# A change to a kernel

A Trainium2 kernel in raw Bass. Each change is traced through the code before it is run; then its result is given, and at the end why.

## The inputs

From the reference program:

~~~python
D_MODEL = 1024
BATCH = 1
SEQ = 128
DEPTH = 2
DEC_BATCH = 1
DEC_SEQ = 256
PAST_LEN = 128
GRID_W = 64
HA = 4
DHA = 64
A_W = HA * 2 * DHA
POOL_WINDOWS = (2, 4, 8, 16)
POOL_G = 4
POOL_GC = 128
POOL_W = POOL_G * POOL_GC
HC = 8
KVC = 2
REPC = HC // KVC
DHC = 64
WINDOW = 128
C_W = HC * DHC
N_BRANCH = 3
BRANCH_W = 512
QBLK = 128
SPLITS = (A_W, A_W, A_W, POOL_W, C_W, KVC * DHC, KVC * DHC)
IN_W = sum(SPLITS)
ROPE_BASE = 10000.0
ROT_HALF = 32
D_FF = 2816
N_EXP = 8
TOP_K = 2
D_FF_E = 1408
N_DENSE = (DEPTH + 1) // 2
N_MOE = DEPTH // 2
EPS = 1e-6
NEG_INF = -1e30
kernel_name = "hybrid_diffusion_prefix_step"
F32 = jnp.float32
_drawn_inputs = setup_inputs
def setup_inputs(seed: int = 0) -> dict:
    key = jax.random.key(seed)
    ks = iter(jax.random.split(key, 40))
    def nrm(shape, scale=1.0):
        return jax.random.normal(next(ks), shape, F32) * scale
    def gain(shape):
        return 1.0 + nrm(shape, 0.05)
    D = D_MODEL
    return {
        "x_prompt": nrm((BATCH, SEQ, D)),
        "x_sample": nrm((DEC_BATCH, DEC_SEQ, D)),
        "cache_diff_k": nrm((DEC_BATCH, DEPTH, PAST_LEN, HA, 2, DHA)),
        "cache_diff_v": nrm((DEC_BATCH, DEPTH, PAST_LEN, HA, 2 * DHA)),
        "cache_win_k": nrm((DEC_BATCH, DEPTH, PAST_LEN, KVC, DHC)),
        "cache_win_v": nrm((DEC_BATCH, DEPTH, PAST_LEN, KVC, DHC)),
        "c": nrm((DEC_BATCH, D)),
        "c_ctx": nrm((D,)),
        "w_ada": nrm((DEPTH, D, 6 * D), 0.5 * D ** -0.5),
        "b_ada": nrm((DEPTH, 6 * D), 0.01),
        "norm1_g": gain((DEPTH, D)),
        "norm2_g": gain((DEPTH, D)),
        "w_in": nrm((DEPTH, D, IN_W), D ** -0.5),
        "w_gate": nrm((DEPTH, D, N_BRANCH * D), D ** -0.5),
        "lam_p": nrm((DEPTH, 4, DHA), 0.1),
        "subln_g": gain((DEPTH, 2 * DHA)),
        "w_pool": nrm((DEPTH, POOL_G, POOL_GC, POOL_GC), POOL_GC ** -0.5),
        "pool_scale": gain((DEPTH, POOL_W)),
        "sink": nrm((DEPTH, HC), 0.5),
        "w_branch": nrm((DEPTH, N_BRANCH, BRANCH_W, D), BRANCH_W ** -0.5),
        "w_out": nrm((DEPTH, D, D), D ** -0.5),
        "w_ff_gate": nrm((N_DENSE, D, D_FF), D ** -0.5),
        "w_ff_up": nrm((N_DENSE, D, D_FF), D ** -0.5),
        "w_ff_down": nrm((N_DENSE, D_FF, D), D_FF ** -0.5),
        "w_router": nrm((N_MOE, D, N_EXP), D ** -0.5),
        "w_ex_gate": nrm((N_MOE, N_EXP, D, D_FF_E), D ** -0.5),
        "w_ex_up": nrm((N_MOE, N_EXP, D, D_FF_E), D ** -0.5),
        "w_ex_down": nrm((N_MOE, N_EXP, D_FF_E, D), D_FF_E ** -0.5),
        "final_g": gain((D,)),
    }
def setup_inputs(seed=0):
    import zlib
    import numpy as np
    out = dict(_drawn_inputs(seed))
    spreads = {}
    factors = {'cache_win_k': 3.122,
     'cache_win_v': 3.073,
     'b_ada': 2.898,
     'subln_g': 4.454,
     'pool_scale': 4.079,
     'sink': 22.681,
     'norm2_g': 2.674}
    for name, (base, spread) in spreads.items():
        noise = np.random.default_rng([zlib.crc32(name.encode()), seed]).standard_normal(out[name].shape)
        drawn = base * np.exp(spread * noise) if base else spread * noise
        out[name] = __import__('jax').numpy.asarray(drawn.astype(out[name].dtype))
    for name, factor in factors.items():
        out[name] = (out[name] * factor).astype(out[name].dtype)
    return out
~~~

## The kernel

This version passes the check below. Parts that the changes do not touch are left out, as marked.

~~~python
import math
from contextlib import ExitStack
import numpy as np
import concourse.bass as bass
from concourse import mybir
F32 = mybir.dt.float32
F32R = mybir.dt.float32r
ALU = mybir.AluOpType
ACT = mybir.ActivationFunctionType
X = mybir.AxisListType.X
P = 128
D = 1024
KD = D // P
DEPTH = 2
BLK = 3
T = BLK * P
GRID_W = 64
HA, DHA = 4, 64
HC, KVC, DHC = 8, 2, 64
WINDOWS = (2, 4, 8, 16)
EPS = 1e-6
NEG = -1e30
A_COLS = HA * 2 * DHA
IN_W = 3 * A_COLS + 512 + HC * DHC + 2 * KVC * DHC
D_FF = 2816
F_U = 1408
KF = F_U // P
N_EXP = 8
N_HALF = D_FF // F_U
RING = 3
SLOT = 16 * P
N_WIN = IN_W // 256
ORDER = (1, 0, 2)
N_MIX = N_WIN + 3 * 6 + 4
GU = KF
DOWN = ((0, 1), (2, 3), (4, 5), (6, 7), (8,), (9,), (10,))
UNIT = GU + len(DOWN)
assert N_MIX % RING == 0 and UNIT % RING == 0
BASE = (0, N_MIX + N_HALF * UNIT)
STAGED = (0, 1, 2, 3, 8, 9, 10)
WIN_INC = N_WIN + 1
KV_SLOTS = (2, 3, 4, 5, 10)
N_TR = len(STAGED) + 1
N_ADA = 6 * D // P
ADA_RING = 2
R_BADA, R_N1, R_N2, R_PS, R_SUB, R_C, R_CTX, R_FIN, R_END = 0, 48, 56, 64, 68, 69, 77, 85, 93
# ... lines 47 to 50 left out
    def mean_minus_self(n, w):
        m = np.zeros((n, n), np.float32)
        for t in range(n):
            lo, hi = max(t - w // 2, 0), min(t + w - w // 2, n)
            m[lo:hi, t] = np.float32(1.0) / np.float32(hi - lo)
            m[t, t] -= 1.0
        return m
# ... lines 58 to 77 left out
C_MASK, C_ROPE, C_TRI, C_POOL = 128, 384, 512, 576
POOL_COLS = 4 * (T + 2 * P)
def prefix_step_kernel(nc, a, outs, const):
    y_prompt, y_sample, new_dk, new_dv, new_wk, new_wv = outs
    ctx = ExitStack()
    with ctx:
        top = [(nc.sbuf_base + 31) // 32 * 32]
        sb_end = nc.sbuf_base + nc.sbuf_bytes_remaining
        def at(name, cols, offset, dt=F32, shape=None):
            return nc.alloc_sbuf_tensor_at(name, [P] + list(shape or [cols]), dt, offset=offset)
        def place(name, shape, dt=F32):
            n = int(np.prod(shape)) * 4
            t = nc.alloc_sbuf_tensor_at(name, [P] + list(shape), dt, offset=top[0])
            top[0] += (n + 31) // 32 * 32
            return t
        def sem(name):
            return ctx.enter_context(nc.semaphore(name))
        raw = place("raw", [RING, SLOT])
        whi = place("whi", [RING, SLOT], F32R)
        wlo = place("wlo", [RING, SLOT], F32R)
        ada = place("ada", [ADA_RING, KD, P])
# ... lines 99 to 115 left out
        cols = place("cols", [DEPTH, R_END])
        silc = place("silc", [2, KD])
        mods = place("mods", [DEPTH, N_ADA, 2])
# ... lines 119 to 162 left out
        ps = ctx.enter_context(nc.psum_tensor("ps", [P, 8, 512], F32))
        def pair(g):
            return ps[:, 2 * g:2 * g + 2, 0:T]
        raw_in = [sem(f"raw_in{j}") for j in range(RING)]
        hi_done, lo_done, mm_done = sem("hi_done"), sem("lo_done"), sem("mm_done")
        ada_in = [sem(f"ada_in{j}") for j in range(ADA_RING)]
        ada_used, ada_read = sem("ada_used"), sem("ada_read")
# ... lines 170 to 191 left out
        n_init = 3 + 8 * DEPTH + 2
        def gate_slot(l, o, half, j):
            return BASE[l] + N_WIN + 6 * o + 3 * half + j
        def branch_slot(l, o, half):
            return gate_slot(l, o, half, 2)
        def out_slot(l, j):
            return BASE[l] + N_WIN + 18 + j
        def wide_slots(l):
            return [gate_slot(l, o, half, j) for o in range(3) for half in range(2) for j in range(2)] + [
                out_slot(l, j) for j in range(4)]
        PER_WIDE = N_ADA // len(wide_slots(0))
        def ada_ps(l, j):
            bank = 7 if l == 0 else 2 * (wide_slots(0)[j // PER_WIDE] % 2)
            return ps[:, bank, 384 + 2 * j:386 + 2 * j]
        def raw_wait(eng, n, more=0):
            eng.wait_ge(raw_in[n % RING], more + 32 * (n // RING + 1))
        block = ctx.enter_context(nc.Block())
        @block.sync
        def _(sp):
            def halves(n, dst, src, axis_cols=None):
                if n >= RING:
                    sp.wait_ge(lo_done, n - RING + 1)
                for i in range(2):
                    sp.dma_start(dst[i], src[i]).then_inc(raw_in[n % RING], 16)
            def k_by_cols(n, w, k, c0, width):
                d = raw[:, n % RING, 0:k * width].rearrange("p (k c) -> p k c", k=k)
                s = w.rearrange("(k p) c -> p k c", p=P)[:, :, c0:c0 + width]
                halves(n, [d[:, 0:k // 2], d[:, k // 2:k]], [s[:, 0:k // 2], s[:, k // 2:k]])
            sp.dma_start(cst[:, :], const[:, 0:C_POOL]).then_inc(init_in, 16)
            sp.dma_start(xtok[:, 0, :], a["x_prompt"][0]).then_inc(init_in, 16)
            sp.dma_start(xtok[:, 1:3, :], a["x_sample"][0].rearrange("(b p) d -> p b d", p=P)).then_inc(init_in, 16)
            for l in range(DEPTH):
                for r, src in ((R_BADA, a["b_ada"][l]), (R_N1, a["norm1_g"][l]), (R_N2, a["norm2_g"][l]),
                               (R_PS, a["pool_scale"][l]), (R_SUB, a["subln_g"][l]), (R_C, a["c"][0]),
                               (R_CTX, a["c_ctx"]), (R_FIN, a["final_g"])):
                    rows = src.shape[0] // P
                    sp.dma_start(vrows[r:r + rows, l, :], src.rearrange("(r c) -> r c", c=P)).then_inc(init_in, 16)
            sp.dma_start(lamrow[:, :, :].rearrange("p a b c -> p (a b c)"),
                         a["lam_p"].rearrange("(o l) r d -> o (l r d)", o=1).to_broadcast([P, DEPTH * 4 * DHA])
                         ).then_inc(init_in, 16)
            sp.dma_start(sinkr[:, :, :].rearrange("p l h -> p (l h)"),
                         a["sink"].rearrange("(o l) h -> o (l h)", o=1).to_broadcast([P, DEPTH * HC])
                         ).then_inc(init_in, 16)
            for l in range(DEPTH):
                for s in range(N_WIN):
                    k_by_cols(BASE[l] + s, a["w_in"][l], KD, 256 * s, 256)
                for o, br in enumerate(ORDER):
                    for half in range(2):
                        for j in range(2):
                            k_by_cols(gate_slot(l, o, half, j), a["w_gate"][l], KD,
                                      br * D + 512 * half + 256 * j, 256)
                        k_by_cols(branch_slot(l, o, half), a["w_branch"][l, br], 4, 512 * half, 512)
                for j in range(4):
                    k_by_cols(out_slot(l, j), a["w_out"][l], KD, 256 * j, 256)
                n0 = BASE[l] + N_MIX
                with sp.Fori(0, N_HALF if l == 0 else N_EXP) as u:
                    if l == 0:
                        wg = a["w_ff_gate"][0][:, bass.ds(u * F_U, F_U)]
                        wu = a["w_ff_up"][0][:, bass.ds(u * F_U, F_U)]
                        wd = a["w_ff_down"][0][bass.ds(u * F_U, F_U), :]
                    else:
                        wg, wu, wd = (a[f"w_ex_{x}"][0, bass.ds(u, 1)].rearrange("e k c -> (e k) c")
                                      for x in ("gate", "up", "down"))
                    wg, wu, wd = (w.rearrange("(k p) c -> p k c", p=P) for w in (wg, wu, wd))
                    for s in range(UNIT):
                        j = s % RING
                        sp.wait_ge(lo_done, u * UNIT + (n0 + s - RING + 1))
                        if s < GU:
                            d = raw[:, j, :].rearrange("p (w k c) -> p w k c", w=2, k=KD)
                            pieces = [(d[:, 0], wg[:, :, s * P:(s + 1) * P]), (d[:, 1], wu[:, :, s * P:(s + 1) * P])]
                        else:
                            f = DOWN[s - GU]
                            d = raw[:, j, 0:len(f) * D].rearrange("p (k c) -> p k c", c=D)
                            h = D // 2
                            pieces = [(d[:, :, i * h:(i + 1) * h], wd[:, f[0]:f[-1] + 1, i * h:(i + 1) * h])
                                      for i in range(2)]
                        for dst, src in pieces:
                            sp.dma_start(dst, src).then_inc(raw_in[j], 16)
        @block.gpsimd
        def _(pool):
            pool.memset(epsc[:, :], EPS)
            pool.memset(ones[:, :], 1.0).then_inc(ones_set, 1)
            def ada_loads(l):
                w = a["w_ada"][l].rearrange("(k p) c -> p k c", p=P)
                for j in range(N_ADA):
                    n = l * N_ADA + j
                    if n >= ADA_RING:
                        pool.wait_ge(ada_used, n - ADA_RING + 1)
                    pool.dma_start(ada[:, n % ADA_RING], w[:, :, j * P:(j + 1) * P]).then_inc(ada_in[n % ADA_RING], 16)
            def layer_loads(l):
                if l == 0:
                    pool.wait_ge(v_ev, 2)
                    pool.wait_ge(lam_done, DEPTH)
                else:
                    pool.wait_ge(merge_done, 6 * l)
                ck = a["cache_win_k"][0, l].rearrange("t g d -> t (g d)")
                pool.dma_start(ctxk[:, 0:512], a["cache_diff_k"][0, l].rearrange("t h m d -> t (h m d)")).then_inc(layer_in[l], 16)
                for i in range(2):
                    for g in range(2):
                        pool.dma_start(ctxk[:, 512 + g * 128 + i * 64:512 + g * 128 + i * 64 + 64],
                                       ck[:, g * 64:(g + 1) * 64]).then_inc(layer_in[l], 16)
                pool.dma_start(ctxv[:, 0:512], a["cache_diff_v"][0, l].rearrange("t h e -> t (h e)")).then_inc(layer_in[l], 16)
                pool.dma_start(ctxv[:, 512:640], a["cache_win_v"][0, l].rearrange("t g d -> t (g d)")).then_inc(layer_in[l], 16)
                pool.dma_start(wpool[:, :, :], a["w_pool"][l].rearrange("g c e -> c g e")).then_inc(layer_in[l], 16)
                pool.wait_ge(h_ready, 2 * l + 1)
                pool.dma_start(poolm[:, :, :].rearrange("p g c -> p (g c)"), const[:, C_POOL:C_POOL + POOL_COLS]).then_inc(poolm_in, 16)
            ada_loads(0)
            layer_loads(0)
            pool.dma_start(wrout[:, :, :], a["w_router"][0].rearrange("(k p) e -> p k e", p=P)).then_inc(wrout_in, 16)
            ada_loads(1)
            pool.wait_ge(unit_done, 1 + N_HALF)
            layer_loads(1)
        @block.tensor
        def _(pe):
            def mm3(out, s, m, first, last, **kw):
                pe.matmul(out, s[0], m[0], start=first, stop=False, **kw)
                pe.matmul(out, s[0], m[1], start=False, stop=False, **kw)
                return pe.matmul(out, s[1], m[0], start=False, stop=last, **kw)
            def slot(n, k):
                return [w[:, n % RING, :].rearrange("p (k c) -> p k c", k=k) for w in (whi, wlo)]
            def ada_chunk(l, j):
                n = l * N_ADA + j
                pe.wait_ge(ada_in[n % ADA_RING], 16 * (n // ADA_RING + 1))
                for k in range(KD):
                    mm = pe.matmul(ada_ps(l, j), ada[:, n % ADA_RING, k, :], silc[:, :, k],
                                   start=(k == 0), stop=(k == KD - 1))
                mm.then_inc(ada_used, 1)
            def sum_squares(i):
                pe.wait_ge(sq_done, i + 1)
                for k in range(KD):
                    mm = pe.matmul(ps[:, 6, 0:T], ones[:, :], macc[:, k, :], start=(k == 0), stop=(k == KD - 1))
                mm.then_inc(ssq_done, 1)
            def rot_transposes(l, ti):
                r = N_TR * l + ti
                pe.wait_ge(rope_done, len(STAGED) * l + ti + 1)
                if r >= 1:
                    pe.wait_ge(tr_evac, r)
                for c in range(2):
                    for b in range(BLK):
                        src = kcd[:, b, c * P:(c + 1) * P] if ti == 6 else stage[:, ti % 2, b, c * P:(c + 1) * P]
                        mm = pe.transpose(ps[:, 4 + c, b * P:(b + 1) * P], src, ident)
                mm.then_inc(tr_done, 1)
# ... lines 334 to 393 left out
                def transposes(i):
                    t, m = i // per, i % per
                    if m == 0:
                        pe.wait_ge(p_done, st0 + t + 1)
                    if it0 + i >= 2:
                        pe.wait_ge(pt_evac, it0 + i - 1)
                    for kb in range(1 if t % 3 == 0 else 3):
                        mm = pe.transpose(ps[:, 4 + (it0 + i) % 2, kb * P:(kb + 1) * P],
                                          ebuf[:, t % 2, m, kb * P:(kb + 1) * P], ident)
                    mm.then_inc(tp_done, 1)
# ... lines 404 to 429 left out
                if kind == 0:
                    pe.wait_ge(osq_done, l + 1)
                    for h in range(4):
                        mm = pe.matmul(ps[:, h, 0:T], ones[:, :], osq[:, h, :], start=True, stop=True)
                    mm.then_inc(oss_done, 1)
            def wide(l, n, w, x):
                if l == 0:
                    i = wide_slots(0).index(n)
                    for j in range(PER_WIDE * i, PER_WIDE * (i + 1)):
                        ada_chunk(1, j)
                for j in range(2):
                    for k in range(KD):
                        mm = mm3(ps[:, 2 * (n % 2) + j, 0:T], [y[:, k, j * P:(j + 1) * P] for y in w],
                                 [y[:, k, :] for y in x], k == 0, k == KD - 1)
                mm.then_inc(mm_done, 1)
            def branch(l, o):
                for half in range(2):
                    i = 6 * l + 2 * o + half
                    for j in range(2):
                        n = gate_slot(l, o, half, j)
# ... lines 450 to 466 left out
            def out_projection(l):
                pe.wait_ge(merged_ready, l + 1)
                pe.wait_ge(gate_evac, 12 * (l + 1))
                for j in range(4):
                    n = out_slot(l, j)
                    pe.wait_ge(lo_done, n + 1)
                    if j >= 2:
                        pe.wait_ge(out_evac, 4 * l + j - 1)
                    wide(l, n, slot(n, KD), (hhi, hlo))
# ... lines 476 to 491 left out
            def units(l):
                n0 = BASE[l] + N_MIX
                h0 = 0 if l == 0 else N_HALF * GU
                u0 = 1 + (0 if l == 0 else N_HALF)
                pe.wait_ge(h_ready, 2 * l + 2)
                pe.wait_ge(out_evac, 4 * (l + 1))
                with pe.Fori(0, N_HALF if l == 0 else N_EXP) as u:
                    for s in range(GU):
                        pe.wait_ge(lo_done, u * UNIT + (n0 + s + 1))
                        if s == 1:
                            pe.wait_ge(unit_done, u + u0)
                        if s >= 2:
                            pe.wait_ge(hid_done, u * GU + (h0 + s - 1))
                        w = [x[:, s % RING, :].rearrange("p (w k c) -> p w k c", w=2, k=KD) for x in (whi, wlo)]
                        for j in range(2):
                            for k in range(KD):
                                mm = mm3(ps[:, 2 * (s % 2) + j, 0:T], [y[:, j, k, :] for y in w],
                                         [y[:, k, :] for y in (hhi, hlo)], k == 0, k == KD - 1)
                        mm.then_inc(mm_done, 1)
                    for i, f in enumerate(DOWN):
                        s = GU + i
                        pe.wait_ge(lo_done, u * UNIT + (n0 + s + 1))
                        pe.wait_ge(hid_done, u * GU + (h0 + GU))
                        w = [x[:, s % RING, 0:len(f) * D].rearrange("p (k c) -> p k c", c=D) for x in (whi, wlo)]
                        for c, kf in enumerate(f):
                            for m in range(KD):
                                last = kf == KF - 1
                                st = [y[:, c, m * P:(m + 1) * P] for y in w]
                                mm3(ps[:, 2 + m // 2, (m % 2) * 256:(m % 2 + 1) * 256], st,
                                    [y[:, kf, P:T] for y in (hidhi, hidlo)], kf == 0 and m % 2 == 0, last,
                                    skip_group_check=True)
                                mm = mm3(ps[:, 6 + m // 4, (m % 4) * P:(m % 4 + 1) * P], st,
                                         [y[:, kf, 0:P] for y in (hidhi, hidlo)], kf == 0 and m % 4 == 0, last,
                                         skip_group_check=True)
                        mm.then_inc(mm_done, 1)
# ... lines 527 to 561 left out
        def _(act):
            copy = ACT.Copy
            def hi(n):
                raw_wait(act, n)
                if n >= RING:
                    act.wait_ge(mm_done, n - RING + 1)
                act.activation(whi[:, n % RING, :], raw[:, n % RING, :], copy).then_inc(hi_done, 1)
            def square(i):
                act.activation(macc[:, :, :], xT[:, :, :], ACT.Square).then_inc(sq_done, 1)
                act.wait_ge(ssq_done, i + 1)
                act.activation(rstd[:, :], ps[:, 6, 0:T], ACT.Sqrt, scale=1.0 / D, bias=epsc[:, 0:1]).then_inc(rms_done, 1)
            def modulate(i):
                act.wait_ge(xn_done, i + 1)
                l, which = i // 2, i % 2
                sh = (SH1, SH2)[which]
                for k in range(KD):
                    for v, t in ((0, slice(P, T)), (1, slice(0, P))):
                        act.activation(macc[:, k, t], macc[:, k, t], ACT.Identity,
                                       scale=amul[:, l, which, k, v:v + 1],
                                       bias=mods[:, l, sh + k, v:v + 1]).then_inc(chain_m, 1)
                act.wait_ge(chain_m, 16 * (i + 1))
                act.activation(hhi[:, :, :], macc[:, :, :], copy).then_inc(hf_done, 1)
            def input_evac(l, s):
                act.wait_ge(mm_done, BASE[l] + s + 1)
                g = s % 2
                src = ps[:, 2 * g:2 * g + 2, :].rearrange("p a c -> p (a c)")[:, 0:BLK * 256].rearrange(
                    "p (b c) -> p b c", b=BLK)
                kv = KV_SLOTS.index(s) if s in KV_SLOTS else None
                if s in STAGED:
                    ti = STAGED.index(s)
                    if ti >= 2:
                        act.wait_ge(tr_done, N_TR * l + ti - 1)
                    if ti == 4:
                        act.wait_ge(kv_out, 16 * (6 * l + 4))
                    if ti == 0 and l:
                        act.wait_ge(kv_out, 16 * 6 * l)
                    act.activation(stage[:, ti % 2], src, copy).then_inc(win_evac, 1)
                    if s == 10:
                        act.activation(vtok[:, :, 512:640], src[:, :, P:256], copy).then_inc(win_evac, 1)
                elif s < 6:
                    act.activation(vtok[:, :, (s - 4) * 256:(s - 3) * 256], src, copy).then_inc(win_evac, 1)
                else:
                    act.activation(utok[:, :, (s - 6) * 256:(s - 5) * 256], src, copy).then_inc(win_evac, 1)
                ev = WIN_INC * l + s + 1 + (s == 10)
                if kv is not None:
                    act.wait_ge(win_evac, ev)
                if s in (2, 3):
                    act.dma_start(new_dk[0, l].rearrange("t h m d -> t (h m d)")[:, (s - 2) * 256:(s - 1) * 256],
                                  stage[:, STAGED.index(s) % 2, 0, :]).then_inc(kv_out, 16)
                if s in (4, 5):
                    act.dma_start(new_dv[0, l].rearrange("t h e -> t (h e)")[:, (s - 4) * 256:(s - 3) * 256],
                                  vtok[:, 0, (s - 4) * 256:(s - 3) * 256]).then_inc(kv_out, 16)
                if s == 10:
                    act.dma_start(new_wk[0, l].rearrange("t g d -> t (g d)"), stage[:, 0, 0, 0:P]).then_inc(kv_out, 16)
                    act.dma_start(new_wv[0, l].rearrange("t g d -> t (g d)"), vtok[:, 0, 512:640]).then_inc(kv_out, 16)
            def turned_evac(l, ti):
                act.wait_ge(tr_done, N_TR * l + ti + 1)
                src = ps[:, 4:6, 0:T]
                if ti < 2:
                    act.activation(qTA[:, 2 * ti:2 * ti + 2, :], src, copy, scale=DHA ** -0.5).then_inc(tr_evac, 1)
                elif ti < 4:
                    act.activation(kTA[:, 2 * ti - 4:2 * ti - 2, 0:T], src, copy).then_inc(tr_evac, 1)
                elif ti < 6:
                    act.activation(qTC[:, 2 * ti - 8:2 * ti - 6, :], src, copy, scale=DHC ** -0.5).then_inc(tr_evac, 1)
                elif ti == 6:
                    act.activation(kTC[:, :, 0:T], src, copy).then_inc(tr_evac, 1)
                else:
                    act.activation(kTA[:, :, T:512], ps[:, 4, :].rearrange("p (h c) -> p h c", h=4), copy)
                    act.activation(kTC[:, :, T:512], ps[:, 5, 0:256].rearrange("p (h c) -> p h c", h=2),
                                   copy).then_inc(tr_evac, 1)
            def pooling(l):
                act.wait_ge(pool_mm, l + 1)
                act.activation(pooled[:, :, :], ps[:, 0:4, 0:T], copy).then_inc(pool_ev, 1)
                act.wait_ge(pooly_mm, l + 1)
                for g in range(4):
                    x = act.activation(oraw[:, g, :], ps[:, 4 + g, 0:T], copy, scale=cols[:, l, R_PS + g:R_PS + g + 1])
                    x.then_inc(chain_p, 1)
                act.wait_ge(chain_p, 4 * (l + 1))
                act.activation(ohi[:, :, :], oraw[:, :, :], copy).then_inc(oh_done, 1)
            def attention(l, kind):
                st0, it0, per = 24 * l + 12 * kind, 36 * l + 12 * kind, 1 + kind
                def exps(t):
                    p, nk = t % 2, (P if t % 3 == 0 else T)
                    act.wait_ge(nmax_done, st0 + t + 1)
                    if t >= 2:
                        act.wait_ge(tp_done, it0 + per * (t - 1))
                    for m in range(2):
                        x = act.activation(ebuf[:, p, m, 0:nk], ps[:, 2 * p + m, 0:nk], ACT.Exp,
                                           bias=small[:, p, m:m + 1], accum_out=small[:, p, 2 + m:3 + m])
                    if kind == 1:
                        x = act.activation(small[:, p, 6:8], small[:, p, 4:6], ACT.Exp)
                    x.then_inc(e_done, 1)
                def pt_copy(i):
                    act.wait_ge(tp_done, it0 + i + 1)
                    n = it0 + i
                    if n >= 2:
                        act.wait_ge(pv_done, n - 1)
                    nk = P if (i // per) % 3 == 0 else T
                    act.activation(pt[:, n % 2, 0:nk], ps[:, 4 + n % 2, 0:nk], copy).then_inc(pt_evac, 1)
                def o_copy(h):
                    act.wait_ge(pv_done, it0 + 3 * per * (h + 1))
                    act.activation(oraw[:, h, :], ps[:, 6 + h % 2, 0:T], copy).then_inc(o_evac, 1)
                if kind == 0:
                    act.wait_ge(kv_out, 16 * 6 * (l + 1))
# ... lines 666 to 683 left out
                act.wait_ge(mm_done, branch_slot(l, kind, 1) + 1)
                act.activation(ohi[:, :, :], oraw[:, :, :], copy).then_inc(oh_done, 1)
            def gate_out(l, o, half, j):
                n = gate_slot(l, o, half, j)
                act.wait_ge(mm_done, n + 1)
                i = 6 * l + 2 * o + half
                if i:
                    act.wait_ge(merge_done, i)
                act.activation(gbuf[:, 2 * j:2 * j + 2, :], pair(n % 2), ACT.Sigmoid).then_inc(gate_evac, 1)
            def units(l):
                n0 = BASE[l] + N_MIX
                h0 = 0 if l == 0 else N_HALF * GU
                with act.Fori(0, N_HALF if l == 0 else N_EXP) as u:
                    def unit_hi(s):
                        act.wait_ge(raw_in[s % RING], u * (32 * UNIT // RING) + 32 * ((n0 + s) // RING + 1))
                        act.wait_ge(mm_done, u * UNIT + (n0 + s - RING + 1))
                        used = SLOT if s < GU else len(DOWN[s - GU]) * D
                        act.activation(whi[:, s % RING, 0:used], raw[:, s % RING, 0:used], copy).then_inc(hi_done, 1)
                    unit_hi(0)
                    unit_hi(1)
                    for s in range(UNIT):
                        if s + 2 < UNIT:
                            unit_hi(s + 2)
                        if s < GU:
                            act.wait_ge(mm_done, u * UNIT + (n0 + s + 1))
                            if s >= 2:
                                act.wait_ge(hid_done, u * GU + (h0 + s - 1))
                            act.activation(sil[:, s % 2, :], ps[:, 2 * (s % 2), 0:T], ACT.Silu).then_inc(sil_done, 1)
            act.wait_ge(x_tr, 1)
            act.activation(xT[:, :, :], ps[:, :, 0:T], copy).then_inc(x_ev, 1)
            act.wait_ge(v_tr, 1)
            act.activation(cols[:, :, :], ps[:, 4, 0:256].rearrange("p (l c) -> p l c", l=2)[:, :, 0:R_END],
                           copy).then_inc(v_ev, 1)
            act.wait_ge(v_ev, 1)
            act.activation(silc[:, :, :], cols[:, 0, R_C:R_FIN].rearrange("p (v k) -> p v k", v=2),
                           ACT.Silu).then_inc(silc_ready, 1)
            act.wait_ge(lam_sums, 1)
            act.activation(lamp[:, :, :], lamp[:, :, :], ACT.Exp).then_inc(v_ev, 1)
            act.wait_ge(x_ev, 1)
            for l in range(DEPTH):
                b0 = BASE[l]
                if l:
                    act.wait_ge(unit_done, 1 + N_HALF)
                square(2 * l)
                modulate(2 * l)
                hi(b0)
                hi(b0 + 1)
                for s in range(N_WIN):
                    hi(b0 + s + 2)
                    input_evac(l, s)
                    if s - 1 in STAGED:
                        turned_evac(l, STAGED.index(s - 1))
                turned_evac(l, 6)
                turned_evac(l, 7)
                pooling(l)
                for o in range(3):
                    if o:
                        attention(l, o - 1)
                    for half in range(2):
                        for j in range(2):
                            n = gate_slot(l, o, half, j)
                            hi(n + 2)
                            gate_out(l, o, half, j)
                        hi(branch_slot(l, o, half) + 2)
                act.wait_ge(merge_done, 6 * (l + 1))
                act.activation(hhi[:, :, :], macc[:, :, :], copy).then_inc(mh_done, 1)
                for j in range(4):
                    if j < 2:
                        hi(out_slot(l, j + 2))
                act.wait_ge(out_evac, 4 * (l + 1))
                square(2 * l + 1)
                modulate(2 * l + 1)
                if l == 1:
                    act.wait_ge(rt_sub, 1)
                    act.activation(rsm[:, :, 8:16], rsm[:, :, 0:8], ACT.Exp).then_inc(rt_exp, 1)
                    act.wait_ge(gb_done, 1)
                    act.activation(gbc[:, :, :], ps[:, :, 0:T], copy).then_inc(gbc_ready, 1)
                units(l)
            act.wait_ge(unit_done, 1 + N_HALF + N_EXP)
            square(2 * DEPTH)
            act.wait_ge(xn_done, 5)
# ... lines 765 to 777 left out
        def _(dve):
            count = [0]
            def link(ins):
                count[0] += 1
                ins.then_inc(chain_v, 1)
                dve.wait_ge(chain_v, count[0])
            def lo(n):
                dve.wait_ge(hi_done, n + 1)
                dve.tensor_tensor(wlo[:, n % RING, :], raw[:, n % RING, :], whi[:, n % RING, :].bitcast(F32),
                                  ALU.subtract).then_inc(lo_done, 1)
            def normalise(i):
                dve.wait_ge(rms_done, i + 1)
                link(dve.reciprocal(rstd[:, :], rstd[:, :]))
                dve.tensor_tensor(macc[:, :, :], xT[:, :, :], rstd[:, :].unsqueeze(1).to_broadcast([P, KD, T]),
                                  ALU.mult).then_inc(xn_done, 1)
                if i < 2 * DEPTH:
                    dve.wait_ge(hf_done, i + 1)
                    dve.tensor_tensor(hlo[:, :, :], macc[:, :, :], hhi[:, :, :].bitcast(F32),
                                      ALU.subtract).then_inc(h_ready, 1)
            def modulations(l):
                dve.wait_ge(ada_used, N_ADA * (l + 1))
                run = N_ADA if l == 0 else PER_WIDE
                for j in range(0, N_ADA, run):
                    b = cols[:, l, R_BADA + j:R_BADA + j + run].unsqueeze(2).to_broadcast([P, run, 2])
                    bank = 7 if l == 0 else 2 * (wide_slots(0)[j // PER_WIDE] % 2)
                    src = ps[:, bank, 384 + 2 * j:384 + 2 * (j + run)].rearrange("p (j v) -> p j v", v=2)
                    link(dve.tensor_tensor(mods[:, l, j:j + run, :], src, b, ALU.add))
                for which, (sc, g) in enumerate(((SC1, R_N1), (SC2, R_N2))):
                    link(dve.tensor_scalar(amul[:, l, which], mods[:, l, sc:sc + KD, :], 1.0, None, ALU.add))
                    link(dve.tensor_tensor(amul[:, l, which], amul[:, l, which],
                                           cols[:, l, g:g + KD].unsqueeze(2).to_broadcast([P, KD, 2]), ALU.mult))
                lam_init = 0.8 - 0.6 * math.exp(-0.3 * l)
                link(dve.tensor_scalar(subg[:, l:l + 1], cols[:, l, R_SUB:R_SUB + 1], 1.0 - lam_init, None, ALU.mult))
            def rotate(l, ti):
# ... lines 812 to 814 left out
                for b in range(2):
# ... lines 816 to 829 left out
                    else:
                        x.then_inc(rope_done, 1)
                        dve.wait_ge(rope_done, len(STAGED) * l + ti + 1)
                if ti == 6:
                    src = stage[:, ti % 2, :, 0:P]
# ... lines 835 to 839 left out
            def attention(l, kind):
                st0 = 24 * l + 12 * kind
                def maxima(t):
                    p, nk = t % 2, (P if t % 3 == 0 else T)
                    dve.wait_ge(s_done, st0 + t + 1)
                    x = dve.tensor_reduce(small[:, p, 0:2], ps[:, 2 * p:2 * p + 2, 0:nk], X, ALU.max, negate=True)
                    if kind == 1:
                        hp = t // 3
                        link(x)
                        link(dve.tensor_tensor(small[:, p, 0:2], small[:, p, 0:2], nsink[:, l, 2 * hp:2 * hp + 2], ALU.min))
                        x = dve.tensor_tensor(small[:, p, 4:6], small[:, p, 0:2], sinkr[:, l, 2 * hp:2 * hp + 2], ALU.add)
                    x.then_inc(nmax_done, 1)
                def normal(t):
# ... lines 853 to 858 left out
                    if kind == 0:
                        link(dve.tensor_scalar(small[:, p, 9:10], small[:, p, 9:10], neglam[:, l:l + 1], None, ALU.mult))
                        link(dve.tensor_scalar(e[0], e[0], small[:, p, 8:9], None, ALU.mult))
                        dve.scalar_tensor_tensor(e[0], e[1], small[:, p, 9:10], e[0], ALU.mult, ALU.add).then_inc(p_done, 1)
                    else:
                        dve.tensor_scalar(e[0], e[0], small[:, p, 8:9], None, ALU.mult)
# ... lines 865 to 877 left out
            def o_low(l, o):
                dve.wait_ge(oh_done, 3 * l + o + 1)
                dve.tensor_tensor(olo[:, :, :], oraw[:, :, :], ohi[:, :, :].bitcast(F32), ALU.subtract).then_inc(o_ready, 1)
            def merge(l, o, half):
                dve.wait_ge(mm_done, branch_slot(l, o, half) + 1)
                dve.wait_ge(gate_evac, 12 * l + 4 * o + 2 * half + 2)
                dst = macc[:, 4 * half:4 * half + 4, :]
                if o == 0:
                    dve.tensor_tensor(dst, gbuf[:, :, :], ps[:, 4:8, 0:T], ALU.mult).then_inc(merge_done, 1)
                else:
                    link(dve.tensor_tensor(gbuf[:, :, :], gbuf[:, :, :], ps[:, 4:8, 0:T], ALU.mult))
                    dve.tensor_tensor(dst, dst, gbuf[:, :, :], ALU.add).then_inc(merge_done, 1)
            def residual(l, n, j):
                dve.wait_ge(mm_done, n + 1)
                for c in range(2):
                    m = 2 * j + c
                    for v, t in ((0, slice(P, T)), (1, slice(0, P))):
                        x = dve.scalar_tensor_tensor(xT[:, m, t], ps[:, 2 * (n % 2) + c, t], mods[:, l, G1 + m, v:v + 1],
                                                     xT[:, m, t], ALU.mult, ALU.add)
                x.then_inc(out_evac, 1)
            def router():
# ... lines 899 to 913 left out
                link(dve.tensor_reduce(mx, lg, X, ALU.max))
                dve.tensor_tensor(lg, lg, mx.unsqueeze(2).to_broadcast([P, BLK, 8]), ALU.subtract).then_inc(rt_sub, 1)
                dve.wait_ge(rt_exp, 1)
                link(dve.tensor_tensor(gates[:, :, :], gates[:, :, :], rsm[:, :, 8:16], ALU.mult))
# ... lines 918 to 921 left out
            def units(l):
                n0 = BASE[l] + N_MIX
                h0 = 0 if l == 0 else N_HALF * GU
                per = 2 + (l == 1)
                c0 = 0 if l == 0 else N_HALF * GU * 2
                with dve.Fori(0, N_HALF if l == 0 else N_EXP) as u:
                    def unit_lo(s):
                        used = SLOT if s < GU else len(DOWN[s - GU]) * D
                        dve.wait_ge(hi_done, u * UNIT + (n0 + s + 1))
                        dve.tensor_tensor(wlo[:, s % RING, 0:used], raw[:, s % RING, 0:used],
                                          whi[:, s % RING, 0:used].bitcast(F32), ALU.subtract).then_inc(lo_done, 1)
                    def hop(ins, s, i):
                        ins.then_inc(chain_u, 1)
                        dve.wait_ge(chain_u, u * (GU * per) + (c0 + s * per + i))
                    unit_lo(0)
                    unit_lo(1)
                    for s in range(UNIT):
                        if s + 2 < UNIT:
                            unit_lo(s + 2)
                        if s < GU:
                            dve.wait_ge(sil_done, u * GU + (h0 + s + 1))
                            hop(dve.tensor_tensor(val[:, s % 2, :], sil[:, s % 2, :], ps[:, 2 * (s % 2) + 1, 0:T], ALU.mult), s, 1)
                            if l == 1:
                                hop(dve.tensor_tensor(val[:, s % 2, :], val[:, s % 2, :], gbc[:, bass.ds(u, 1), :].rearrange("p a t -> p (a t)"), ALU.mult), s, 2)
                            hop(dve.tensor_copy(hidhi[:, s, :], val[:, s % 2, :]), s, per)
                            dve.tensor_tensor(hidlo[:, s, :], val[:, s % 2, :], hidhi[:, s, :].bitcast(F32),
                                              ALU.subtract).then_inc(hid_done, 1)
                    dve.wait_ge(mm_done, u * UNIT + (n0 + UNIT))
                    for m in range(KD):
                        for v, t, src in ((0, slice(P, T), ps[:, 2 + m // 2, (m % 2) * 256:(m % 2 + 1) * 256]),
                                          (1, slice(0, P), ps[:, 6 + m // 4, (m % 4) * P:(m % 4 + 1) * P])):
                            x = dve.scalar_tensor_tensor(xT[:, m, t], src, mods[:, l, G2 + m, v:v + 1], xT[:, m, t],
                                                         ALU.mult, ALU.add)
                    x.then_inc(unit_done, 1)
# ... lines 956 to 962 left out
            for l in range(DEPTH):
                dve.tensor_scalar(neglam[:, l:l + 1], neglam[:, l:l + 1], -(0.8 - 0.6 * math.exp(-0.3 * l)), None,
                                  ALU.add).then_inc(lam_done, 1)
            dve.wait_ge(lam_done, DEPTH)
            modulations(0)
            for l in range(DEPTH):
                b0 = BASE[l]
                normalise(2 * l)
                lo(b0)
                lo(b0 + 1)
                for s in range(N_WIN):
                    lo(b0 + s + 2)
                    if s in STAGED:
                        rotate(l, STAGED.index(s))
                o_low(l, 0)
                for o in range(3):
# ... lines 979 to 981 left out
                    for half in range(2):
                        for j in range(2):
                            lo(gate_slot(l, o, half, j) + 2)
                        lo(branch_slot(l, o, half) + 2)
                        merge(l, o, half)
                dve.wait_ge(mh_done, l + 1)
                dve.tensor_tensor(hlo[:, :, :], macc[:, :, :], hhi[:, :, :].bitcast(F32), ALU.subtract).then_inc(merged_ready, 1)
                for j in range(4):
                    if j < 2:
                        lo(out_slot(l, j + 2))
                    residual(l, out_slot(l, j), j)
                if l == 0:
                    modulations(1)
                normalise(2 * l + 1)
                if l == 1:
                    router()
                units(l)
            normalise(2 * DEPTH)
_INS = ["x_prompt", "x_sample", "cache_diff_k", "cache_diff_v", "cache_win_k", "cache_win_v", "c", "c_ctx",
# ... lines 1001 to 1003 left out
_OUTS = [(1, 128, 1024), (1, 256, 1024), (1, 2, 128, 4, 2, 64), (1, 2, 128, 4, 128), (1, 2, 128, 2, 64),
         (1, 2, 128, 2, 64)]
def kernel(**inputs):
# ... lines 1007 to 1010 left out
    for name in _INS:
        x = np.ascontiguousarray(inputs[name])
        arrays[f"in_{name}_dram"] = x
        args[name] = nc.dram_tensor(f"in_{name}_dram", x.shape, mybir.dt.from_np(x.dtype), kind="ExternalInput").ap()
    const = shape_constants()
    arrays["shape_constants_dram"] = const
    cap = nc.dram_tensor("shape_constants_dram", const.shape, F32, kind="ExternalInput").ap()
    outs = [nc.dram_tensor(f"out_{i}_dram", s, F32, kind="ExternalOutput").ap() for i, s in enumerate(_OUTS)]
# ... lines 1019 to 1022 left out
~~~

## The check

Each version is built for the chip and then run in the instruction-level simulator with its race detector on. The run must end, and the outputs must be finite and agree with the reference within bounds. A version can fail by a data race, a semaphore race, a deadlock, NaN or inf, wrong values, a read of memory that it has not written, or a refusal by the build. The simulator fills memory that was never written with NaN and refuses most reads of bytes that still belong to an earlier tile.

## Change 1, to the kernel above

~~~diff
--- before.py
+++ after.py
@@ -217,6 +217,13 @@
                 d = raw[:, n % RING, 0:k * width].rearrange("p (k c) -> p k c", k=k)
                 s = w.rearrange("(k p) c -> p k c", p=P)[:, :, c0:c0 + width]
                 halves(n, [d[:, 0:k // 2], d[:, k // 2:k]], [s[:, 0:k // 2], s[:, k // 2:k]])
+            def modulation(l, first, count):
+                w = a["w_ada"][l].rearrange("(k p) c -> p k c", p=P)
+                for j in range(first, first + count):
+                    n = l * N_ADA + j
+                    if n >= ADA_RING:
+                        sp.wait_ge(ada_used, n - ADA_RING + 1)
+                    sp.dma_start(ada[:, n % ADA_RING], w[:, :, j * P:(j + 1) * P]).then_inc(ada_in[n % ADA_RING], 16)
             sp.dma_start(cst[:, :], const[:, 0:C_POOL]).then_inc(init_in, 16)
             sp.dma_start(xtok[:, 0, :], a["x_prompt"][0]).then_inc(init_in, 16)
             sp.dma_start(xtok[:, 1:3, :], a["x_sample"][0].rearrange("(b p) d -> p b d", p=P)).then_inc(init_in, 16)
@@ -232,16 +239,21 @@
             sp.dma_start(sinkr[:, :, :].rearrange("p l h -> p (l h)"),
                          a["sink"].rearrange("(o l) h -> o (l h)", o=1).to_broadcast([P, DEPTH * HC])
                          ).then_inc(init_in, 16)
+            modulation(0, 0, N_ADA)
             for l in range(DEPTH):
                 for s in range(N_WIN):
                     k_by_cols(BASE[l] + s, a["w_in"][l], KD, 256 * s, 256)
                 for o, br in enumerate(ORDER):
                     for half in range(2):
                         for j in range(2):
+                            if l == 0:
+                                modulation(1, PER_WIDE * (4 * o + 2 * half + j), PER_WIDE)
                             k_by_cols(gate_slot(l, o, half, j), a["w_gate"][l], KD,
                                       br * D + 512 * half + 256 * j, 256)
                         k_by_cols(branch_slot(l, o, half), a["w_branch"][l, br], 4, 512 * half, 512)
                 for j in range(4):
+                    if l == 0:
+                        modulation(1, PER_WIDE * (12 + j), PER_WIDE)
                     k_by_cols(out_slot(l, j), a["w_out"][l], KD, 256 * j, 256)
                 n0 = BASE[l] + N_MIX
                 with sp.Fori(0, N_HALF if l == 0 else N_EXP) as u:
@@ -267,17 +279,14 @@
                                       for i in range(2)]
                         for dst, src in pieces:
                             sp.dma_start(dst, src).then_inc(raw_in[j], 16)
+            for s in range(2):
+                n = BASE[1] + N_MIX + N_EXP * UNIT + s
+                halves(n, [raw[:, n % RING, i * 8:(i + 1) * 8] for i in range(2)],
+                       [a["w_router"][0, i * P:(i + 1) * P, :] for i in range(2)])
         @block.gpsimd
         def _(pool):
             pool.memset(epsc[:, :], EPS)
             pool.memset(ones[:, :], 1.0).then_inc(ones_set, 1)
-            def ada_loads(l):
-                w = a["w_ada"][l].rearrange("(k p) c -> p k c", p=P)
-                for j in range(N_ADA):
-                    n = l * N_ADA + j
-                    if n >= ADA_RING:
-                        pool.wait_ge(ada_used, n - ADA_RING + 1)
-                    pool.dma_start(ada[:, n % ADA_RING], w[:, :, j * P:(j + 1) * P]).then_inc(ada_in[n % ADA_RING], 16)
             def layer_loads(l):
                 if l == 0:
                     pool.wait_ge(v_ev, 2)
@@ -295,10 +304,8 @@
                 pool.dma_start(wpool[:, :, :], a["w_pool"][l].rearrange("g c e -> c g e")).then_inc(layer_in[l], 16)
                 pool.wait_ge(h_ready, 2 * l + 1)
                 pool.dma_start(poolm[:, :, :].rearrange("p g c -> p (g c)"), const[:, C_POOL:C_POOL + POOL_COLS]).then_inc(poolm_in, 16)
-            ada_loads(0)
             layer_loads(0)
             pool.dma_start(wrout[:, :, :], a["w_router"][0].rearrange("(k p) e -> p k e", p=P)).then_inc(wrout_in, 16)
-            ada_loads(1)
             pool.wait_ge(unit_done, 1 + N_HALF)
             layer_loads(1)
         @block.tensor
@@ -697,13 +704,10 @@
                     def unit_hi(s):
                         act.wait_ge(raw_in[s % RING], u * (32 * UNIT // RING) + 32 * ((n0 + s) // RING + 1))
                         act.wait_ge(mm_done, u * UNIT + (n0 + s - RING + 1))
-                        used = SLOT if s < GU else len(DOWN[s - GU]) * D
+                        used = len(DOWN[s - GU]) * D if GU <= s < UNIT else SLOT
                         act.activation(whi[:, s % RING, 0:used], raw[:, s % RING, 0:used], copy).then_inc(hi_done, 1)
-                    unit_hi(0)
-                    unit_hi(1)
                     for s in range(UNIT):
-                        if s + 2 < UNIT:
-                            unit_hi(s + 2)
+                        unit_hi(s + 2)
                         if s < GU:
                             act.wait_ge(mm_done, u * UNIT + (n0 + s + 1))
                             if s >= 2:
@@ -726,8 +730,9 @@
                     act.wait_ge(unit_done, 1 + N_HALF)
                 square(2 * l)
                 modulate(2 * l)
-                hi(b0)
-                hi(b0 + 1)
+                if l == 0:
+                    hi(b0)
+                    hi(b0 + 1)
                 for s in range(N_WIN):
                     hi(b0 + s + 2)
                     input_evac(l, s)
@@ -748,8 +753,7 @@
                 act.wait_ge(merge_done, 6 * (l + 1))
                 act.activation(hhi[:, :, :], macc[:, :, :], copy).then_inc(mh_done, 1)
                 for j in range(4):
-                    if j < 2:
-                        hi(out_slot(l, j + 2))
+                    hi(out_slot(l, j + 2))
                 act.wait_ge(out_evac, 4 * (l + 1))
                 square(2 * l + 1)
                 modulate(2 * l + 1)
@@ -926,18 +930,15 @@
                 c0 = 0 if l == 0 else N_HALF * GU * 2
                 with dve.Fori(0, N_HALF if l == 0 else N_EXP) as u:
                     def unit_lo(s):
-                        used = SLOT if s < GU else len(DOWN[s - GU]) * D
+                        used = len(DOWN[s - GU]) * D if GU <= s < UNIT else SLOT
                         dve.wait_ge(hi_done, u * UNIT + (n0 + s + 1))
                         dve.tensor_tensor(wlo[:, s % RING, 0:used], raw[:, s % RING, 0:used],
                                           whi[:, s % RING, 0:used].bitcast(F32), ALU.subtract).then_inc(lo_done, 1)
                     def hop(ins, s, i):
                         ins.then_inc(chain_u, 1)
                         dve.wait_ge(chain_u, u * (GU * per) + (c0 + s * per + i))
-                    unit_lo(0)
-                    unit_lo(1)
                     for s in range(UNIT):
-                        if s + 2 < UNIT:
-                            unit_lo(s + 2)
+                        unit_lo(s + 2)
                         if s < GU:
                             dve.wait_ge(sil_done, u * GU + (h0 + s + 1))
                             hop(dve.tensor_tensor(val[:, s % 2, :], sil[:, s % 2, :], ps[:, 2 * (s % 2) + 1, 0:T], ALU.mult), s, 1)
@@ -968,8 +969,9 @@
             for l in range(DEPTH):
                 b0 = BASE[l]
                 normalise(2 * l)
-                lo(b0)
-                lo(b0 + 1)
+                if l == 0:
+                    lo(b0)
+                    lo(b0 + 1)
                 for s in range(N_WIN):
                     lo(b0 + s + 2)
                     if s in STAGED:
@@ -987,8 +989,7 @@
                 dve.wait_ge(mh_done, l + 1)
                 dve.tensor_tensor(hlo[:, :, :], macc[:, :, :], hhi[:, :, :].bitcast(F32), ALU.subtract).then_inc(merged_ready, 1)
                 for j in range(4):
-                    if j < 2:
-                        lo(out_slot(l, j + 2))
+                    lo(out_slot(l, j + 2))
                     residual(l, out_slot(l, j), j)
                 if l == 0:
                     modulations(1)
~~~

### Trace

1. The hunks, in order.
 - SP gains `modulation(l, first, count)`: DMA writes into `ada[:, n % 2]`, waits on `ada_used`, increments of `ada_in[n % 2]`.
 - SP calls `modulation(0, 0, 48)` after the initial loads. In layer 0 it calls `modulation(1, 3*i, 3)` before each gate slot's load and each output-projection slot's load.
 - SP gains two tail loads into `raw` slots 0 and 1, from `w_router`.
 - Pool loses `ada_loads` and both calls with their `ada_used` waits.
 - ACT `units`: `used` covers s ≥ UNIT, the two leading `unit_hi` calls go, and `unit_hi(s + 2)` always runs. `hi(b0)`, `hi(b0 + 1)` run in layer 0 only; `hi(out_slot(l, j + 2))` runs for all four j.
 - DVE: the same changes for `unit_lo` and `lo`.

2. Constants. `IN_W` = 1536 + 512 + 512 + 256 = 2816, so `N_WIN` = 11. `N_MIX` = 11 + 18 + 4 = 33, `UNIT` = 11 + 7 = 18, `BASE` = (0, 69). `N_ADA` = 48. `wide_slots(0)` has 12 + 4 = 16 entries, so `PER_WIDE` = 3. Gate (o, half, j) has index 4o + 2half + j and output slot j has index 12 + j. The new calls use the same indices, so chunk numbers agree with those `wide` consumes.

3. `modulation(0, 0, 48)` now precedes every `w_in` load. Can it block for ever? Chunk n ≥ 2 waits `ada_used` ≥ n − 1, so the last, n = 47, waits for 46. DVE runs `modulations(0)`, which waits `ada_used` ≥ 48, before its first `lo(b0)`. The passing version therefore cannot have had the PE wait on `lo_done` before its 48 layer-0 chunks. These need `silc`, made from `vrows`, whose DMAs are issued earlier on SP. No `raw` slot is needed, so this first batch drains.

4. Is the ring itself ordered? Chunk n overwrites slot n % 2 after `ada_used` ≥ n − 1, which means chunk n − 2 has been multiplied. The increment sits on that chunk's last matmul, and the Trainium skill states for PSUM that an update attached to the engine instruction fires at completion, while for the tensor engine matmuls complete in program order. The previous fill of the same `ada_in` was awaited by the PE before that chunk, so two DMAs never share one count in flight. Closed.

5. Pool without `ada_loads(0)`: does `layer_loads(0)` start too early? It still waits `v_ev` ≥ 2 and `lam_done` ≥ 2. ACT's second `v_ev` increment follows its waits on `x_tr` and `v_tr`, so the initial transposes are finished. The removed waits added only order after PE chunks, which read `ada` and `silc`. `poolm` and `wrout` still follow `h_ready`. The printed lines show no lost order; the addresses of `ctxk` and `ctxv` are left out.

6. Layer 0 gates on SP. Before gate index i, `modulation(1, 3i, 3)` handles n = 48 + 3i, 49 + 3i, 50 + 3i, with waits `ada_used` ≥ 47 + 3i, 48 + 3i, 49 + 3i. When every chunk of earlier wide slots is done, `ada_used` = 48 + 3i. The third wait asks for one more, so SP stops until the PE has multiplied the first chunk of wide slot i itself. Only afterwards does SP issue the `raw` load of that slot. Question: can the PE run that first chunk before the slot's weights are loaded?

7. Inside `wide`, the chunks come first: `ada_chunk(1, j)` for three j, then the products. What matters is the caller's wait. For gates, the caller is `branch`, whose lines after `n = gate_slot(l, o, half, j)` are left out, so index 0 to 11 cannot be settled there.

8. For the output projection the caller is printed:
`n = out_slot(l, j)`, `pe.wait_ge(lo_done, n + 1)`, ..., `wide(l, n, slot(n, KD), (hhi, hlo))`.
Take j = 0: n = 0 + 11 + 18 + 0 = 29. The PE waits `lo_done` ≥ 30 before it runs chunks 36, 37, 38 of layer 1.

9. SP at the same place: `modulation(1, 36, 3)` gives n = 84, 85, 86, with waits 83, 84, 85. Layer 0's 48 chunks plus gate indices 0 to 11 with 3 each give `ada_used` = 48 + 36 = 84. The first two waits pass. The third, `ada_used` ≥ 85, needs chunk 36, which stands in `wide` behind the PE's wait for `lo_done` ≥ 30.

10. Can `lo_done` reach 30 without SP? `lo_done` rises only by one per `lo(n)` in order here, so 30 means `lo(29)`. `lo(29)` waits `hi_done` ≥ 30, and `hi(29)` runs `raw_wait(act, 29)`: `raw_in[2]` ≥ 32 × (29 // 3 + 1) = 320. Slots 2, 5, ..., 26 are nine loads, 288. The remaining 32 come from slot 29's two halves, issued by `k_by_cols(out_slot(l, 0), ...)`, directly after `modulation(1, 36, 3)` on SP. SP is the only engine that loads `raw`. The cycle of needs: SP's `ada_used` wait needs the PE past `lo_done` ≥ 30, that needs DVE past `hi_done` ≥ 30, that needs ACT past `raw_in[2]` ≥ 320, and that needs SP.

11. Could another instruction supply `ada_used` number 85? The only increment printed is in `ada_chunk`. DVE's `modulations(1)` expects exactly 96 in total, and the 16 `wide` calls of layer 0 supply 48 after the first 48. A third `ada` slot would be needed for SP to issue three chunks ahead, but `ADA_RING` = 2. In the old code this was harmless, because Pool waited while SP loaded `raw` independently. The suspicion follows to a failure.

12. The hand-over of slots between phases. Layer 0: ACT and DVE now process 33 and 34 in the output loop (j = 2, 3). In `units`, s + 2 runs 2 to 19 per trip. Trip u = 0, s = 19 covers 33 + 19 = 52, the second slot of trip 1; trip u = 1 ends at 70 = `BASE[1]` + 1. Skipping `hi(b0)`, `hi(b0 + 1)` in layer 1 therefore leaves counts whole. For slot 69 the wait is 192 + 32 × (51 // 3 + 1) = 768 = 32 × (69 // 3 + 1). Closed.

13. The tail: layer 1 ends with u = 7, covering 102 + 126 + 18 = 246 and 247. SP loads them as n = 246 and 247 with two increments of 16 each, so the waits are met. `whi` copies a full `SLOT` of which only 16 columns are new; the rest is older written weights, which no matmul consumes. `halves` waits `lo_done` ≥ 244 and 245, so the overwritten slots 243 and 244 have been read. Closed.

14. Weighing. Slot hand-over, tail loads and Pool's removed waits close on printed lines or show no fault. SP's third wait before output slot 29 cannot be met: it needs a chunk that the PE runs only after slot 29 has been loaded and split, and SP loads it afterwards. This does not depend on timing. If `branch` also waits for its slot first, the same stop occurs already at gate slot 11. No output after that is written, so the forecast is a hang.

Verdict before the run: it deadlocks (chance of passing: 2 in 100).

### Result

The version deadlocked.

~~~text
DeadlockException: Deadlock detected!
simulate(): machine quiescent with 17 timeline(s) still parked — deadlock:
  core 0 I-10534: parked on SemWait { wait: SyncWait { sync_type: semaphore, id: 103, ant_name: Some("hi_done"), wait_mode: sem_ge_imm, wait_value: Some(12), wait_reg: None }, receive_overhead_ns: 7 }
  core 0 I-2266: parked on SemWait { wait: SyncWait { sync_type: semaphore, id: 125, ant_name: Some("rope_done"), wait_mode: sem_ge_imm, wait_value: Some(6), wait_reg: None }, receive_overhead_ns: 12 }
  core 0 I-259: parked on SemWait { wait: SyncWait { sync_type: semaphore, id: 108, ant_name: Some("ada_used"), wait_mode: sem_ge_imm, wait_value: Some(49), wait_reg: None }, receive_overhead_ns: 0 }
[cut]
~~~

## Trying a fix

Step 6 names the wait; the message shows it biting at gate slot 11, earlier than step 9's slot 29. I-259 is parked on `ada_used` >= 49: `modulation(1, 0, 3)`, n = 50, asks for layer 1's first chunk before SP loads slot 11. I-10534, on `hi_done` >= 12, matches `lo(11)`, placed before `rotate(0, 5)`; so I-2266's `rope_done` >= 6, the wait of `rot_transposes(0, 5)`, stays unmet and the PE never reaches the chunk. The list is cut; ACT is likely in `hi(11)`. Loading only the own slot first would still fail: `hi(12)` stands before `input_evac(0, 10)`. Since `hi(n + 3)` needs slot n's products, loads through n + 2 suffice. Output slots 31 and 32 need only load 32, so their chunks can precede the `Fori`.

~~~diff
--- before.py
+++ after.py
@@ -218,4 +218,6 @@
                 s = w.rearrange("(k p) c -> p k c", p=P)[:, :, c0:c0 + width]
                 halves(n, [d[:, 0:k // 2], d[:, k // 2:k]], [s[:, 0:k // 2], s[:, k // 2:k]])
+                if n - 2 in wide_slots(0):
+                    modulation(1, PER_WIDE * wide_slots(0).index(n - 2), PER_WIDE)
             def modulation(l, first, count):
                 w = a["w_ada"][l].rearrange("(k p) c -> p k c", p=P)
@@ -247,13 +249,11 @@
                     for half in range(2):
                         for j in range(2):
-                            if l == 0:
-                                modulation(1, PER_WIDE * (4 * o + 2 * half + j), PER_WIDE)
                             k_by_cols(gate_slot(l, o, half, j), a["w_gate"][l], KD,
                                       br * D + 512 * half + 256 * j, 256)
                         k_by_cols(branch_slot(l, o, half), a["w_branch"][l, br], 4, 512 * half, 512)
                 for j in range(4):
-                    if l == 0:
-                        modulation(1, PER_WIDE * (12 + j), PER_WIDE)
                     k_by_cols(out_slot(l, j), a["w_out"][l], KD, 256 * j, 256)
+                if l == 0:
+                    modulation(1, PER_WIDE * 14, 2 * PER_WIDE)
                 n0 = BASE[l] + N_MIX
                 with sp.Fori(0, N_HALF if l == 0 else N_EXP) as u:
~~~

SP now waits for the first chunk of slot n only after loading n + 2, which no step before that chunk can need more of. Chunk order and the total of 96 stay: fourteen wide slots through `k_by_cols`, six chunks after the output loop. Slot 32 waits for `residual` of slot 30, which needs `lo(32)`, already loaded. The untested hand-over in `units`, the tail loads and aliases in left-out lines could hide another fault, but their printed counts agree. Chance of passing: 83 in 100.

The patched version passed the check.

The run confirms that the cycle is gone and that the hand-over and tail loads pass with it; no run tested each hunk alone, and the patched version was not run on a chip. The patch cures the fault. The forecast's "only after loading n + 2" is false for slots 31 and 32, whose chunks follow load 32. For the gate slots the argument also rests on the body of `branch` and on the PE's call order, which are left out; there the run alone bears it out. It gives up overlap: loads 33 and 34 wait until the PE is in slot 32.

## Why change 1 failed

SP serves its queue in program order, so a wait placed ahead of a load must be satisfiable without that load, and without any later one. In the first kernel Pool held the `ada_used` waits, and SP loaded `raw` independently.

A chip would hang too: the Trainium skill's page on hangs lists unsatisfiable semaphore waits as a cause.

The trace in hindsight. The forecast was right, and step 6 holds the mechanism. The place was wrong. Step 7's "index 0 to 11 cannot be settled there" is true of `branch` alone, but the printed look-ahead points to index 0: `lo(b0 + s + 2)` stands before `rotate`, and `rot_transposes` waits on `rope_done`. That the PE calls the transposes before `branch` stands in left-out lines; the message, with I-2266 parked on `rope_done` >= 6, settles it.

Step 14 names as the stop the "third wait before output slot 29"; the true stop is before gate slot 11. Its condition "If `branch` also waits" is not needed, since the PE is held in the transposes of ti = 5. The counts of steps 8 to 10 are right, but the failing run never came that far. Steps 12 and 13 were not reached either; the patched version ran that hand-over and the tail loads, and passed.

To carry over. When loads move onto an in-order queue that also feeds another ring, compare each new wait with what the consumers can supply before the next load, counting the look-ahead of the conversion engines that stand between that load and the consumer.
